# A change to a kernel

A Trainium2 kernel in raw Bass. Each change is traced through the code before it is run; then its result is given, and at the end why.

## The inputs

From the reference program:

~~~python
D_MODEL = 1024
BATCH = 1
SEQ = 512
DEPTH = 2
N_MIXERS = 2
N_SSD_LAYERS = (DEPTH + N_MIXERS - 1) // N_MIXERS
N_LRU_LAYERS = DEPTH // N_MIXERS
SSD_EXPAND = 2
SSD_D_INNER = SSD_EXPAND * D_MODEL
SSD_HEADDIM = 64
SSD_HEADS = SSD_D_INNER // SSD_HEADDIM
SSD_GROUPS = 4
SSD_HPG = SSD_HEADS // SSD_GROUPS
SSD_D_STATE = 128
SSD_CONV = 4
SSD_CHUNK = 128
SSD_CONV_DIM = SSD_D_INNER + 2 * SSD_GROUPS * SSD_D_STATE
SSD_IN_DIM = SSD_D_INNER + SSD_CONV_DIM + SSD_HEADS
LRU_WIDTH = 1280
LRU_HEADS = 10
LRU_BLOCK = LRU_WIDTH // LRU_HEADS
LRU_CONV = 4
LRU_C = 8.0
D_FF = 4 * D_MODEL
FFN_CONV = 3
EPS = 1e-6
N_EVEN = (DEPTH + 1) // 2
N_ODD = DEPTH // 2
HGRN_DIM = D_MODEL // 2
HGRN_HEAD_DIM = 128
HGRN_HEADS = HGRN_DIM // HGRN_HEAD_DIM
HGRN_CHUNK = 64
S5_DIM = D_MODEL - HGRN_DIM
S5_GROUP = 16
S5_GROUPS = S5_DIM // S5_GROUP
S5_STATE = 64
S5_DT_MIN = 1e-3
S5_DT_MAX = 1e-1
EVEN_IN = 4 * HGRN_DIM + S5_DIM
MLA_HEADS = 8
MLA_Q_RANK = 384
MLA_KV_RANK = 256
def setup_inputs(seed=0):
    out = dict(first_inputs(seed))
    for name, value in second_inputs(seed + 1).items():
        if name != "x":
            out[name + "_2"] = value
    return out
def setup_inputs(seed=0):
    import zlib
    import numpy as np
    out = dict(_drawn_inputs(seed))
    spreads = {}
    factors = {'ssd_conv_b': 3.292,
     'lru_b_gx': 8.0,
     'lru_b_ga': 8.0,
     'lru_b_out': 3.267,
     'ffn_conv_b': 3.815,
     'norm_mix_g_2': 6.161,
     'norm_ffn_g_2': 5.36,
     'final_norm_g_2': 8.309,
     'hgrn_lb_logits_2': 3.295,
     'hgrn_norm_g_2': 8.0,
     's5_a_re_2': 64.0,
     's5_a_im_2': 64.0,
     's5_log_dt_2': 64.0,
     's5_b_re_2': 64.0,
     's5_b_im_2': 64.0,
     's5_c_re_2': 64.0,
     's5_c_im_2': 64.0,
     's5_b_glu_2': 46.584,
     'mla_q_norm_g_2': 8.0,
     'mla_kv_norm_g_2': 8.0,
     'ffn_conv_b_2': 7.817}
    for name, (base, spread) in spreads.items():
        noise = np.random.default_rng([zlib.crc32(name.encode()), seed]).standard_normal(out[name].shape)
        drawn = base * np.exp(spread * noise) if base else spread * noise
        out[name] = __import__('jax').numpy.asarray(drawn.astype(out[name].dtype))
    for name, factor in factors.items():
        out[name] = (out[name] * factor).astype(out[name].dtype)
    return out
~~~

## The kernel

This version passes the check below. Parts that the changes do not touch are left out, as marked.

~~~python
import math
from contextlib import ExitStack
import numpy as np
import concourse.bass as bass
from concourse import mybir
from concourse.alu_op_type import AluOpType as ALU
ACT = mybir.ActivationFunctionType
F32 = mybir.dt.float32
F32R = mybir.dt.float32r
I32 = mybir.dt.int32
AX = mybir.AxisListType
P = 128
T = 512
# ... lines 14 to 21 left out
LRU_W = 1280
NL = LRU_W // P
# ... lines 24 to 30 left out
RING = 5
# ... lines 32 to 35 left out
COLUMNS = [
    ("mix_pre", 16), ("mix_post", 16), ("ffn_pre", 16), ("ffn_post", 16), ("mix_g2", 16), ("ffn_g2", 16),
    ("final_g", 8), ("ssd_conv", 24 * 5), ("ssd_d", 16), ("ssd_norm", 16), ("dt_bias", 1), ("a_log", 1),
    ("lru_bx", 10), ("lru_by", 10), ("lru_conv", 10 * 5), ("lru_bgx", 10), ("lru_bga", 10), ("lru_lam", 10),
    ("lru_bout", 8), ("ffn1_0", 32 * 8), ("ffn1_1", 32 * 8), ("ffn2_0", 22 * 4), ("ffn2_1", 22 * 4),
    ("lb", 8), ("hgrn_g", 4), ("s5_are", 16), ("s5_aim", 16), ("s5_logdt", 16), ("s5_d", 4), ("b_glu", 4),
    ("q_g", 3), ("kv_g", 2), ("freq", 1),
]
COL, _n = {}, 0
for _name, _w in COLUMNS:
    COL[_name] = _n
# ... lines 47 to 56 stand in the diff
    ("od_in", 7, 1024), ("uq", 6, 768), ("uk", 2, 1024), ("uv", 2, 1024), ("od_out", 8, 1024),
    ("f3_up0", 24, 1024), ("f3_dn0", 16, 768), ("f3_up1", 20, 1024), ("f3_dn1", 16, 640),
]
UNIT0, WIDTH, _n = {}, [], 0
for _name, _k, _w in SEGMENTS:
    UNIT0[_name] = _n
    WIDTH += [_w] * _k
    _n += _k
UNITS = _n
# ... lines 66 to 85 stand in the diff
            _n += 1
            if (_t + 1) % _p == 0:
                UNIT_END.append(_n)
    USED[_name] = list(_used)
assert len(UNIT_END) == UNITS
def wait(eng, sem, value):
    if not isinstance(value, int) or value > 0:
        eng.wait_ge(sem, value)
class Chain:
    def __init__(self, eng, sem, n=0):
        self.eng, self.sem, self.n = eng, sem, n
    def __call__(self, ins):
        ins.then_inc(self.sem, 1)
        self.n += 1
        return self.n
    def sync(self):
        self.eng.wait_ge(self.sem, self.n)
    def link(self, ins):
        self(ins)
        self.sync()
        return self.n
def build_program(nc, dram, out_dram):
    ctx = ExitStack()
    with ctx:
        KB = 1024
# ... lines 111 to 119 left out
        BIG, M_, H_ = place["big"], place["m"], place["h"]
        def at(name, offset, shape, dt=F32):
            return nc.alloc_sbuf_tensor_at(name, list(shape), dt, offset=offset)
# ... lines 123 to 133 left out
        raw = at("raw", place["raw"], [P, RING, 1024])
        whi = at("whi", place["whi"], [P, RING, 1024], F32R)
        wlo = at("wlo", place["raw"], [P, RING, 1024], F32R)
# ... lines 137 to 142 left out
        ipre = at("ipre", place["ipre"], [P, T])
# ... lines 144 to 156 left out
        dtT = at("dtT", M_ + 8 * KB, [32, T])
        csT = at("csT", M_ + 10 * KB, [32, T])
        nat = at("nat", M_ + 12 * KB, [P, 3, NC, 32])
        etot = at("etot", M_ + 12 * KB + 1536, [P, 32, NC])
        diag = at("diag", M_ + 14 * KB, [32, 32, NC])
        acol = at("acol", M_ + 14 * KB + 512, [32, 2])
        seg128 = at("seg128", M_ + 15 * KB, [32, 2])
# ... lines 164 to 179 stand in the diff
        ev = at("ev", BIG, [P, 20, T])
        lbv = at("lbv", M_ + 15 * KB, [P, 6, 4])
        seg64 = at("seg64", M_ + 12 * KB, [P, T])
        bcum = at("bcum", BIG + 40 * KB, [P, 4, T])
        kd = at("kd", BIG + 48 * KB, [P, 4, T])
# ... lines 185 to 228 left out
        stat = at("stat", SCR + 8 * KB, [P, 4, 32])
        bank = [ctx.enter_context(nc.psum_tensor(f"bank{b}", [P, T], F32)) for b in range(8)]
        def sem(name):
            return ctx.enter_context(nc.semaphore(name))
        w_in = [sem(f"w_in{s}") for s in range(RING)]
# ... lines 234 to 240 stand in the diff
        out_sem = sem("out_sem")
        n_sq, n_mm, n_rms, n_inv, n_t, n_hi, n_lo = (sem("n_" + s) for s in ("sq", "mm", "rms", "inv", "t", "hi", "lo"))
        s_sq, s_acc, s_mm, s_rms, s_inv = (sem("s_" + s) for s in ("sq", "acc", "mm", "rms", "inv"))
        p_hg, p_hi, p_lo, b_t, x_new = (sem("p_" + s) for s in ("hg", "high", "low", "t", "x"))
        def w(eng, s, v):
            wait(eng, s, v)
        def split_hi(u):
# ... lines 248 to 254 left out
            act.activation(whi[:, s, 0:WIDTH[u]], raw[:, s, 0:WIDTH[u]], ACT.Copy).then_inc(hi_done, 1)
        class Stage:
# ... lines 257 to 259 left out
            def bank(self, t):
                return bank[PLACE[self.name, t][0]]
            def free(self, t):
                return bank_free[PLACE[self.name, t][0]]
            def split_ahead(self, k):
                split_hi(self.u0 + k + RING)
            def unit_ready(self, eng, k):
                w(eng, done, UNIT_END[self.u0 + k])
            def tile_ready(self, eng, t):
                w(eng, done, self.part0 + (t + 1) * self.q)
            def pe_start(self, pe, t):
                b, n = PLACE[self.name, t]
                w(pe, bank_free[b], n)
            def freed(self, eng, t):
                b, n = PLACE[self.name, t]
                w(eng, bank_free[b], n + 1)
# ... lines 276 to 278 left out
            def pe_tile(self, pe, t, rhs, ready=None):
                self.pe_start(pe, t)
                out = self.bank(t)[:]
                kt = 0
                n = sum(self.ks)
                for q, blocks in enumerate(self.ks):
                    u = self.u0 + t * self.q + q
                    s = u % RING
                    w(pe, split_done, u + 1)
                    for b in range(blocks):
                        if ready is not None:
                            ready(kt)
                        hi, lo = rhs(kt)
                        wh, wl = whi[:, s, b * P:b * P + P], wlo[:, s, b * P:b * P + P]
                        pe.matmul(out, wh, hi, start=kt == 0, stop=False)
                        pe.matmul(out, wh, lo, start=False, stop=False)
                        last = pe.matmul(out, wl, hi, start=False, stop=kt == n - 1)
                        kt += 1
                    last.then_inc(done, 1)
        def pe_first(pe, tiles, rhs, ready):
            for st, t in tiles:
                st.pe_start(pe, t)
            n = sum(tiles[0][0].ks)
            q = b = 0
            for kt in range(n):
                ready(kt)
                hi, lo = rhs(kt)
                for st, t in tiles:
                    u = st.u0 + t * st.q + q
                    s = u % RING
                    w(pe, split_done, u + 1)
                    wh, wl = whi[:, s, b * P:b * P + P], wlo[:, s, b * P:b * P + P]
                    out = st.bank(t)[:]
                    pe.matmul(out, wh, hi, start=kt == 0, stop=False)
                    pe.matmul(out, wh, lo, start=False, stop=False)
                    last = pe.matmul(out, wl, hi, start=False, stop=kt == n - 1)
                    if kt == n - 1:
                        last.then_inc(done, st.q)
# ... lines 317 to 323 stand in the diff
        def col(name, k=0, n=1):
            c = COL[name] + k
            if isinstance(c, int):
                return cols[:, c:c + n]
            return cols[:, bass.ds(c, n)]
        class Norm:
            count = dict(sq=0, rms=0, t=0, hi=0)
# ... lines 331 to 341 left out
            def act(self, act, ready):
                for k in range(self.K):
                    ready(act, k)
                    w(act, n_mm, self.sq0 + k - 1)
                    act.activation(sqb[:, (self.sq0 + k) % 2, :], self.squared(k), ACT.Square).then_inc(n_sq, 1)
                w(act, n_mm, self.sq0 + self.K)
                w(act, n_inv, self.r0)
                act.activation(rms[:], bank[7][:], ACT.Sqrt, bias=eps[:], scale=1.0 / self.n).then_inc(n_rms, 1)
                if self.mode == "split":
                    for k in range(self.K):
                        w(act, n_t, self.t0 + k + 1)
                        act.activation(self.hi(k), ntmp[:, (self.t0 + k) % 2, :], ACT.Copy).then_inc(n_hi, 1)
# ... lines 354 to 358 left out
            def dve(self, dve):
# ... lines 360 to 363 left out
                def low(k):
                    w(dve, n_hi, self.h0 + k + 1)
                    dve.tensor_tensor(self.lo(k), ntmp[:, (self.t0 + k) % 2, :], self.hi(k).bitcast(F32),
                                      ALU.subtract).then_inc(n_lo, 1)
                for k in range(self.K):
# ... lines 369 to 373 left out
                    dst = self.src(k) if self.mode == "final" else ntmp[:, b, :]
# ... lines 375 to 392 left out
        class Stat:
# ... lines 394 to 397 left out
            def square(self, act, k, src):
# ... lines 399 to 404 left out
                act.activation(sqb[:, k % 2, :], src, ACT.Square).then_inc(s_sq, 1)
            def root(self, act):
                act.wait_ge(s_mm, self.i + 1)
                w(act, s_inv, self.i)
                act.activation(rms[:], bank[7][:], ACT.Sqrt, bias=eps[:], scale=1.0 / D).then_inc(s_rms, 1)
# ... lines 410 to 423 left out
            def invert(self, dve, dst):
                dve.wait_ge(s_rms, self.i + 1)
                dve.reciprocal(dst, rms[:]).then_inc(s_inv, 1)
# ... lines 427 to 442 left out
        class Pre:
# ... lines 444 to 448 left out
            def act_gain(self, act, k):
                w(act, p_lo, self.h0 + k - 1)
                act.activation(bank[4 + k % 2][:], xT[:, k, :], ACT.Copy, scale=self.gain(k)).then_inc(p_hg, 1)
            def act_split(self, act, k):
                act.wait_ge(p_hg, self.h0 + k + 1)
                act.activation(h_hi[:, k, :], bank[4 + k % 2][:], ACT.Copy).then_inc(p_hi, 1)
# ... lines 455 to 458 left out
            def dve_low(self, dve, k):
                dve.wait_ge(p_hi, self.h0 + k + 1)
                dve.tensor_tensor(h_lo[:, k, :], bank[4 + k % 2][:], h_hi[:, k, :].bitcast(F32),
                                  ALU.subtract).then_inc(p_lo, 1)
# ... lines 463 to 473 left out
            def pe_first(self, pe, tiles):
                pe_first(pe, tiles, rhs_h, lambda kt: self.lo_ready(pe, kt))
                self.stat.pe(pe)
# ... lines 477 to 492 left out
        class FFN:
# ... lines 494 to 516 left out
            def act(self, act, down=None):
                func = ACT.Gelu_apprx_tanh if self.kind == "gelu" else ACT.Silu
                for a in range(2):
                    up, dn, prev = self.up[a], self.dn[a], self.prev[a]
                    for j in range(self.pairs[a]):
# ... lines 522 to 525 left out
                        act.activation(bg[:], tg[:, e, :], ACT.Identity, bias=self.prm_col(j + prev, 3),
                                       scale=self.prm_col(j + prev, 2)).then_inc(self.tap, 1)
# ... lines 528 to 530 left out
                        if self.taps == 2:
                            act.wait_ge(self.u, i * 2 + 2)
                            act.activation(bv[:], tv[:, e, :], ACT.Identity, bias=self.prm_col(j + prev, 7),
                                           scale=self.prm_col(j + prev, 6)).then_inc(self.tap, 1)
# ... lines 535 to 542 left out
            def dve(self, dve, after=None):
                for a in range(2):
# ... lines 545 to 549 left out
                    def conv(dst, src, j, v):
                        n = self.v0 + (j + prev) * self.taps + v
                        dve.wait_ge(self.tap, n + 1)
                        dve.scalar_tensor_tensor(out=dst[:, 1:T], in0=src[:, 0:T - 1],
                                                 scalar=self.prm_col(j + prev, 4 * v + 1), in1=dst[:, 1:T],
                                                 op0=ALU.mult, op1=ALU.add).then_inc(self.c1, 1)
                        dve.wait_ge(self.c1, n + 1)
                        dve.scalar_tensor_tensor(out=dst[:, 2:T], in0=src[:, 0:T - 2],
                                                 scalar=self.prm_col(j + prev, 4 * v), in1=dst[:, 2:T],
                                                 op0=ALU.mult, op1=ALU.add).then_inc(self.cv, 1)
# ... lines 560 to 581 left out
                    for t in range(KD):
                        dn.tile_ready(dve, t)
                        dst = (xT if onto_x else mT)[:, t, :]
# ... lines 585 to 642 left out
        def ssd_pe(pe):
# ... lines 644 to 669 left out
            def z_blocks(n):
                for _, b in zip(range(n), z_next):
# ... lines 672 to 676 left out
                    hi, lo = rhs_h(kt)
                    wh, wl = whi[:, s, kt * P:kt * P + P], wlo[:, s, kt * P:kt * P + P]
# ... lines 679 to 742 left out
        def ssd_act(act, own):
# ... lines 744 to 756 left out
            for t in range(24):
                act.wait_ge(s_u, t + 1)
                act.activation(st.bank(t)[:], ctap[:, t % 2, :], ACT.Identity, bias=col("ssd_conv", t * 5 + 4),
                               scale=col("ssd_conv", t * 5 + 3)).then_inc(s_tap, 1)
# ... lines 761 to 774 left out
            for g in range(SSD_G):
                for q in range(4):
                    i = 4 * g + q
                    for e in range(2):
# ... lines 779 to 782 left out
                        act.activation(ec[:, e, :], bank[4 + e][:], ACT.Exp).then_inc(p_ec, 1)
                        act.wait_ge(p_min, h + 1)
                        act.activation(t1[:, e, :], t1[:, e, :], ACT.Exp).then_inc(p_E, 1)
# ... lines 786 to 793 left out
        def ssd_dve(dve, own):
# ... lines 795 to 798 left out
            dve.tensor_tensor(x, st.bank(0)[0:32, :], ipre[0:32, :], ALU.mult).then_inc(st.free(0), 1)
            st.freed(dve, 0)
            dve.engine_nop().then_inc(dt_dve, 1)
# ... lines 802 to 821 left out
            dve.tensor_tensor(dd[:, 1, :].rearrange("p (c l) -> p c l", c=NC), tot.broadcast_to((32, NC, P)), cs3,
                              ALU.subtract).then_inc(dt_dve, 1)
# ... lines 824 to 826 left out
            for t in range(24):
                b = st.bank(t)
                st.tile_ready(dve, t)
                dve.tensor_tensor(ctap[:, t % 2, :], b[:], ipre[:], ALU.mult).then_inc(s_u, 1)
# ... lines 831 to 849 left out
            def z_scale(i):
                zt.tile_ready(dve, i)
                dve.tensor_tensor(zt.bank(i)[:], zt.bank(i)[:], ipre[:], ALU.mult).then_inc(z_scaled, 1)
            def gate(i):
                dve.wait_ge(z_tanh, i + 1)
                dve.scalar_tensor_tensor(out=zr[:], in0=zr[:], scalar=1.0, in1=zt.bank(i)[:], op0=ALU.add,
                                         op1=ALU.mult).then_inc(zt.free(i), 1)
# ... lines 857 to 864 left out
            for g in range(SSD_G):
# ... lines 866 to 890 left out
                for q in range(4):
# ... lines 892 to 894 left out
                    for e in range(2):
# ... lines 896 to 898 left out
                        dve.tensor_tensor(t1[:, e, :].rearrange("p (c l) -> p c l", c=NC),
                                          bank[4 + e][:].rearrange("p (c l) -> p c l", c=NC),
                                          nat[:, 0, :, h:h + 1].broadcast_to((P, NC, P)), ALU.subtract).then_inc(p_sub, 1)
# ... lines 902 to 910 left out
                    if q:
                        evacuate(i - 1)
                        gate(i - 1)
                z_scale(4 * g + 3)
                evacuate(4 * g + 3)
                gate(4 * g + 3)
            for g in range(SSD_G):
                gnorms[g].dve(dve)
            so = stage["ssd_out"]
# ... lines 920 to 928 stand in the diff
        norm1 = pre("mix_pre", 1)
        post1 = post("mix_post", 1)
        ffn_pre1 = pre("ffn_pre", 1)
        ffn1 = FFN(1, (16, 16), "gelu", "ffn1_1", ffn_pre1)
        ffn_post1 = post("ffn_post", 1)
        def out_pe(pe, st, hi, lo, ready):
            def rhs(kt):
                return hi[:, kt, :], lo[:, kt, :]
# ... lines 937 to 960 stand in the diff
            lam = col("lru_lam", 0, NL)
            own.link(act.activation(lam8[:, 0, :], lam, ACT.Abs))
# ... lines 963 to 1006 stand in the diff
            lam = col("lru_lam", 0, NL)
            v0, u, v, ln = (lam8[:, n, :] for n in range(4))
            dve.wait_ge(l_lam, 1)
            dve.tensor_scalar(v, u, 1.0, None, ALU.add).then_inc(l_lam, 1)
            dve.wait_ge(l_lam, 3)
# ... lines 1012 to 1014 left out
            own.link(dve.tensor_tensor(ln, ln, v, ALU.mult))
            own.link(dve.tensor_scalar(v, u, -0.5, 1.0, ALU.mult, ALU.add))
            own.link(dve.tensor_tensor(v, v, u, ALU.mult))
            own.link(dve.tensor_tensor(ln, ln, v, ALU.max))
# ... lines 1019 to 1028 stand in the diff
                for n in (1, 2, 3):
                    ins = dve.scalar_tensor_tensor(out=xbr[:, j, n:T], in0=ltap[:, j % 2, 0:T - n],
                                                   scalar=col("lru_conv", 5 * j + 3 - n), in1=xbr[:, j, n:T],
                                                   op0=ALU.mult, op1=ALU.add)
                    if n < 3:
                        own.link(ins)
                    else:
# ... lines 1036 to 1075 stand in the diff
                dve.tensor_scalar(mT[:, t, :], so.bank(t)[:], col("lru_bout", t), None, ALU.add).then_inc(so.free(t), 1)
        e_u, e_lb, e_f, e_ln, e_b, e_eb, e_q, e_enb, e_kd, e_d, e_k2e, e_k2 = (
            sem("e_" + s) for s in ("scaled", "lb", "f", "ln", "b", "eb", "q", "enb", "kd", "d", "k2e", "k2"))
        e_tr, e_vn, e_at, e_am, e_ds, e_st, e_o, e_og = (sem("e_" + s) for s in ("tr", "vn", "at", "am", "ds", "st", "o", "og"))
        v_in, v_prm, v_exp, v_bb, v_ca, v_tr, v_wb, v_k0p, v_k0 = (
            sem("v_" + s) for s in ("in", "prm", "exp", "bb", "ca", "tr", "wb", "k0p", "k0"))
        v_bu, v_mm, v_v, v_ct, v_v0, v_w, v_om, v_s, v_y = (
            sem("v_" + s) for s in ("bu", "mm", "v", "ct", "v0", "w", "om", "s", "y"))
        pool_own = sem("pool_own")
        u_y, u_z, u_hi, u_lo, u_sg, u_o, u_ohi, u_olo = (sem("u_" + s) for s in ("y", "z", "hi", "lo", "sg", "o", "ohi", "olo"))
# ... lines 1086 to 1092 left out
        def even_pe(pe):
# ... lines 1094 to 1191 left out
            for t in range(4):
# ... lines 1193 to 1196 left out
                for kt in range(4):
                    if t == 0:
                        w(pe, u_lo, kt + 1)
                    wh, wl = (m[:, s, (b0 + kt) * P:(b0 + kt + 1) * P] for m in (whi, wlo))
# ... lines 1201 to 1203 left out
                last.then_inc(done, 1)
# ... lines 1205 to 1263 left out
        def even_dve(dve, own):
# ... lines 1265 to 1279 left out
            def scale(t):
# ... lines 1281 to 1381 left out
            def s5_body(m):
                first = m == 0
                for r in range(4):
# ... lines 1385 to 1411 left out
                    dve.tensor_tensor_scan(out=flat(sw[:, b]), data0=flat(magt[:, r]), data1=flat(sv[:, b]),
                                           initial=0.0, op0=ALU.mult, op1=ALU.add).then_inc(v_w, 1)
# ... lines 1414 to 1485 left out
        def s5_pool(pool):
# ... lines 1487 to 1500 left out
            first = [t[:, :, 0] for t in (cos, sin)]
# ... lines 1502 to 1542 left out
        SCALE = 192.0 ** -0.5
# ... lines 1544 to 1560 left out
        def small_stage_act(act, st, tiles, per_unit, dst, before=None):
# ... lines 1562 to 1628 left out
        def mla_act(act, own):
            st = stage["od_in"]
            act.dma_start(pos_i[:], dram["positions"].broadcast_to((P, T))).then_inc(a_pos, 16)
# ... lines 1632 to 1643 left out
            def high(h):
                act.wait_ge(a_o, NC * h + NC)
                act.activation(h_hi[:, h, :], bank[h % 2][:], ACT.Copy).then_inc(a_oh, 1)
            for n in range(NA + 2):
                if n < NA:
# ... lines 1649 to 1651 left out
                    act.activation(prb[:, n % 2, 0:L], bank[2 + n % 4][:, 0:L], ACT.Exp, bias=stat[:, 1, n:n + 1],
                                   scale=SCALE, accum_out=stat[:, 2, n:n + 1]).then_inc(a_p, 1)
                if 1 <= n <= NA:
# ... lines 1655 to 1657 left out
                    act.activation(prt[:, (n - 1) % 2, 0:L], bank[6 + (n - 1) % 2][:, 0:L], ACT.Copy).then_inc(a_pt, 1)
# ... lines 1659 to 1661 left out
        def mla_dve(dve, own):
# ... lines 1663 to 1668 left out
            dve.engine_nop().then_inc(a_ang, 1)
            norm3.stat.inverse_ready(dve)
            def scale(t):
                st.tile_ready(dve, t)
                dve.tensor_tensor(od[:, t, :], st.bank(t)[:], ipre[:], ALU.mult).then_inc(st.free(t), 1)
# ... lines 1674 to 1694 left out
            uq = stage["uq"]
# ... lines 1696 to 1704 left out
            dve.engine_nop().then_inc(a_kz, 1)
# ... lines 1706 to 1712 left out
            def low(h):
                dve.wait_ge(a_oh, h + 1)
                dve.tensor_tensor(h_lo[:, h, :], bank[h % 2][:], h_hi[:, h, :].bitcast(F32), ALU.subtract).then_inc(a_ol, 1)
# ... lines 1716 to 1727 left out
            residual_pre_dve(dve, stage["od_out"], ffn_pre3)
        block_ctx = ctx.enter_context(nc.Block())
        @block_ctx.sync
        def _(sp):
            def load(name, k):
# ... lines 1733 to 1739 stand in the diff
            load("ssd_xbc", 1)
            sp.dma_start(cols[:, NGAIN:NCOL], dram["columns"][:, NGAIN:NCOL]).then_inc(c_rest, 16)
            for k in range(2, 24):
                load("ssd_xbc", k)
            for name, units, width in SEGMENTS[2:]:
                for k in range(units):
                    load(name, k)
            for k in range(KD):
                sp.wait_ge(x_out, k + 1)
                sp.dma_start(out_dram[:, k, :], xT[:, k, :]).then_inc(out_sem, 16)
            sp.wait_ge(out_sem, 16 * KD)
        @block_ctx.gpsimd
        def _(pool):
# ... lines 1753 to 1773 left out
            def lows(first, end):
                for u in range(first, end):
                    s, n = u % RING, WIDTH[u]
                    pool.wait_ge(hi_done, u + 1)
                    pool.tensor_tensor(wlo[:, s, 0:n], raw[:, s, 0:n], whi[:, s, 0:n].bitcast(F32), ALU.subtract)\
                        .then_inc(split_done, 1)
                return end
            def squares(u, st, *stats):
                for j in range(6):
                    u = lows(u, min(st.u0 + st.q * (j + 2) + RING, UNITS))
                    stats[0].pool(pool, j)
                u = lows(u, min(st.u0 + st.q * KD + RING, UNITS))
                for stat in stats[1:]:
# ... lines 1787 to 1792 stand in the diff
                if j in (1, 3):
# ... lines 1794 to 1799 stand in the diff
            s5_pool(pool)
            u = residual_squares(pool, u, stage["ev_out"], ffn_pre2.stat, lows)
            u = squares(u, ffn2.dn[1], norm3.stat)
            u = residual_squares(pool, u, stage["od_out"], ffn_pre3.stat, lows)
            squares(u, ffn3.dn[1], final)
        @block_ctx.tensor
        def _(pe):
# ... lines 1807 to 1818 left out
        def _(act):
            own = Chain(act, act_own)
            for k in range(KD // 2):
                act.dma_start(xT[:, 2 * k:2 * k + 2, :], dram["x"][:, 2 * k:2 * k + 2, :]).then_inc(x_in[k], 16)
# ... lines 1823 to 1857 left out
        def _(dve):
# ... lines 1859 to 1881 left out
def _pack(wt, ks):
    K, N = wt.shape
    a, n, q = ks[0], N // P, len(ks)
    t = wt.reshape(q, a, P, n, P).transpose(3, 0, 2, 1, 4)
    return np.ascontiguousarray(t.reshape(n * q, P, a * P))
# ... lines 1887 to 1895 left out
def _layout(a):
    seg, c = {}, {}
    win = a["ssd_w_in"][0]
    seg["ssd_dt"] = _pack(np.tile(win[:, 5120:5152], (1, 4)), (8,))
# ... lines 1900 to 1902 left out
    for f in range(2):
        up = a["ffn_w_up"][f].reshape(D, 2, 32, P).transpose(0, 2, 1, 3)
        down = a["ffn_w_down"][f]
        for h in range(2):
            seg[f"f{f}_up{h}"] = _pack(up[:, 16 * h:16 * h + 16].reshape(D, -1), (8,))
            seg[f"f{f}_dn{h}"] = _pack(down[2048 * h:2048 * h + 2048], (8, 8))
        up2 = a["ffn_w_in_2"][f].reshape(D, 2, 22, P).transpose(0, 2, 1, 3)
        down2 = a["ffn_w_out_2"][f]
        for h, (lo, hi) in enumerate(((0, 12), (12, 22))):
            seg[f"f{f + 2}_up{h}"] = _pack(up2[:, lo:hi].reshape(D, -1), (8,))
            seg[f"f{f + 2}_dn{h}"] = _pack(down2[P * lo:P * hi], ((hi - lo) // 2,) * 2)
# ... lines 1914 to 1920 stand in the diff
    ein = a["even_w_in_2"][0].reshape(D, 5, 512)
    seg["ev_in"] = _pack(np.concatenate([ein[:, n] for n in (4, 1, 2, 0, 3)], axis=1), (8,))
    seg["glu"] = _group(_pack(a["s5_w_glu_2"][0], (4,)), 2)
    seg["ev_out"] = _pack(a["even_w_out_2"][0], (8,))
    oin = a["odd_w_in_2"][0]
    r1, r2 = oin[:, 640:672], oin[:, 672:704]
    seg["od_in"] = _pack(np.concatenate([oin[:, 0:640]] + [r1] * 4 + [r2] * 4, axis=1), (8,))
    uq = a["mla_w_uq_2"][0].reshape(384, 8, 192)
# ... lines 1929 to 1932 left out
    uv = ukv[:, :, 128:256].reshape(2, P, 2, 512).transpose(2, 1, 0, 3)
# ... lines 1934 to 1964 left out
        seg[name] = wide.reshape(P, 2, S5T, 32)
    return seg
def kernel(**inputs):
# ... lines 1968 to 1971 left out
    dram = {}
    for name, v in arrays.items():
        dram[name] = nc.dram_tensor(f"in_{name}", v.shape, mybir.dt.from_np(v.dtype), kind="ExternalInput").ap()
# ... lines 1975 to 1979 left out
~~~

## The check

Each version is built for the chip and then run in the instruction-level simulator with its race detector on. The run must end, and the outputs must be finite and agree with the reference within bounds. A version can fail by a data race, a semaphore race, a deadlock, NaN or inf, wrong values, a read of memory that it has not written, or a refusal by the build. The simulator fills memory that was never written with NaN and refuses most reads of bytes that still belong to an earlier tile.

## Change 1, to the kernel above

~~~diff
--- before.py
+++ after.py
@@ -47,10 +47,15 @@
     _n += _w
 NCOL = _n
 NGAIN = COL["final_g"]
+LRU_ORDER = [("lru_a", 5, 1024), ("lru_g0", 1, 512), ("lru_b", 2, 1024), ("lru_g1", 1, 512), ("lru_c", 2, 1024),
+             ("lru_g2", 1, 512), ("lru_d", 1, 1024), ("lru_g3", 1, 512), ("lru_e", 2, 1024), ("lru_g4", 1, 512),
+             ("lru_f", 8, 1024)]
+SOURCE = {"lru_a": ("lru_in", 0), "lru_b": ("lru_in", 5), "lru_c": ("lru_in", 7), "lru_d": ("lru_in", 9),
+          "lru_e": ("lru_in", 10), "lru_f": ("lru_in", 12), **{f"lru_g{g}": ("lru_gate", g) for g in range(5)}}
 SEGMENTS = [
     ("ssd_dt", 1, 1024), ("ssd_xbc", 24, 1024), ("ssd_z", 16, 1024), ("ssd_out", 16, 1024),
     ("f0_up0", 32, 1024), ("f0_dn0", 16, 1024), ("f0_up1", 32, 1024), ("f0_dn1", 16, 1024),
-    ("lru_in", 20, 1024), ("lru_gate", 5, 512), ("lru_out", 16, 640),
+    *LRU_ORDER, ("lru_out", 16, 640),
     ("f1_up0", 32, 1024), ("f1_dn0", 16, 1024), ("f1_up1", 32, 1024), ("f1_dn1", 16, 1024),
     ("ev_in", 20, 1024), ("glu", 2, 1024), ("ev_out", 8, 1024),
     ("f2_up0", 24, 1024), ("f2_dn0", 16, 768), ("f2_up1", 20, 1024), ("f2_dn1", 16, 640),
@@ -66,20 +71,23 @@
 TILES = [
     ("ssd_dt", 1, 1, 1), ("ssd_xbc", 24, 1, 1), ("ssd_z", 16, 1, 1), ("ssd_out", 8, 2, 1),
     ("f0_up0", 32, 1, 1), ("f0_dn0", 8, 2, 1), ("f0_up1", 32, 1, 1), ("f0_dn1", 8, 2, 1),
-    ("lru_in", 20, 1, 1), ("lru_gate", 20, 1, 4), ("lru_out", 8, 2, 1),
+    *((_n, 4, 1, 4) if _n[4] == "g" else (_n, _k, 1, 1) for _n, _k, _ in LRU_ORDER), ("lru_out", 8, 2, 1),
     ("f1_up0", 32, 1, 1), ("f1_dn0", 8, 2, 1), ("f1_up1", 32, 1, 1), ("f1_dn1", 8, 2, 1),
     ("ev_in", 20, 1, 1), ("glu", 4, 1, 2), ("ev_out", 8, 1, 1),
     ("f2_up0", 24, 1, 1), ("f2_dn0", 8, 2, 1), ("f2_up1", 20, 1, 1), ("f2_dn1", 8, 2, 1),
     ("od_in", 7, 1, 1), ("uq", 12, 1, 2), ("uk", 8, 1, 4), ("uv", 8, 1, 4), ("od_out", 8, 1, 1),
     ("f3_up0", 24, 1, 1), ("f3_dn0", 8, 2, 1), ("f3_up1", 20, 1, 1), ("f3_dn1", 8, 2, 1),
 ]
-WIDE = {"lru_in", "ev_in", "od_in", *(f"f{f}_up{a}" for f in range(4) for a in range(2))}
+WIDE = {"ev_in", "od_in", *(f"f{f}_up{a}" for f in range(4) for a in range(2))}
 PART0, UNIT_END, PLACE, USED = {}, [], {}, {}
+BANKS = {"ssd_dt": (3,), **{_name: range(6) for _name in WIDE}, **{f"lru_g{_g}": (4, 5, 6, 7) for _g in range(5)},
+         "lru_b": (1, 2), "lru_c": (3, 0), "lru_d": (1,), "lru_e": (2, 3)}
 _n, _used = 0, [0] * 8
 for _name, _k, _q, _p in TILES:
     PART0[_name] = _n
     for _t in range(_k):
-        _b = 3 if _name == "ssd_dt" else _t % (6 if _name in WIDE else 4)
+        _banks = BANKS.get(_name, range(4))
+        _b = _banks[_t % len(_banks)]
         PLACE[_name, _t] = _b, _used[_b]
         _used[_b] += 1
         for _ in range(_q):
@@ -164,16 +172,14 @@
         bn = at("bn", M_, [P, NC, P])
         ent = at("ent", M_ + 2 * KB, [P, 3, 512])
         xdd = at("xdd", M_ + 8 * KB, [P, 512])
-        xb_hi = at("xb_hi", BIG, [P, NL, T], F32R)
-        xb_lo = at("xb_lo", BIG + 20 * KB, [P, NL, T], F32R)
-        ybr = at("ybr", BIG + 40 * KB, [P, NL, T])
-        xbr = at("xbr", BIG + 60 * KB, [P, NL, T])
+        xb_hi = at("xb_hi", M_, [P, 3, T], F32R)
+        xb_lo = at("xb_lo", M_ + 6 * KB, [P, 3, T], F32R)
+        ga = at("ga", BIG, [P, NL, T])
+        lth = at("lth", BIG + 20 * KB, [P, NL, T])
+        xbr = at("xbr", BIG + 40 * KB, [P, NL, T])
+        ybr = at("ybr", BIG + 60 * KB, [P, NL, T])
         ltap = at("ltap", BIG + 80 * KB, [P, 2, T])
-        lcv = at("lcv", BIG + 84 * KB, [P, 2, T])
-        gx = at("gx", H_, [P, NL, T])
-        ga = at("ga", H_ + 20 * KB, [P, NL, T])
-        lth = at("lth", BIG, [P, NL, T])
-        lh = at("lh", BIG + 20 * KB, [P, NL, T])
+        lsq = at("lsq", BIG + 84 * KB, [P, 2, T])
         lo_hi = at("lo_hi", BIG, [P, NL, T], F32R)
         lo_lo = at("lo_lo", BIG + 40 * KB, [P, NL, T], F32R)
         lam8 = at("lam8", M_ + 15 * KB, [P, 4, NL])
@@ -234,7 +240,7 @@
         hi_done = sem("hi_done")
         split_done = sem("split_done")
         done = sem("done")
-        bank_free = [sem(f"bank_free{b}") for b in range(6)]
+        bank_free = [sem(f"bank_free{b}") for b in range(8)]
         c_in, c_rest = sem("c_in"), sem("c_rest")
         x_in = [sem(f"x_in{k}") for k in range(0, KD, 2)]
         consts = sem("consts")
@@ -317,7 +323,7 @@
                 b += 1
                 if b == tiles[0][0].ks[q]:
                     q, b = q + 1, 0
-        KS = {"ssd_out": (8, 8), "lru_out": (5, 5), "lru_gate": (1,), "glu": (4,), "uq": (3,), "uk": (2,), "uv": (2,),
+        KS = {"ssd_out": (8, 8), "lru_out": (5, 5), **{f"lru_g{g}": (1,) for g in range(5)}, "glu": (4,), "uq": (3,), "uk": (2,), "uv": (2,),
               "f0_dn0": (8, 8), "f0_dn1": (8, 8), "f1_dn0": (8, 8), "f1_dn1": (8, 8),
               "f2_dn0": (6, 6), "f2_dn1": (5, 5), "f3_dn0": (6, 6), "f3_dn1": (5, 5)}
         stage = {name: Stage(name, KS.get(name, (8,)), q, p) for name, _, q, p in TILES}
@@ -920,9 +926,9 @@
             for t in range(KD):
                 so.tile_ready(dve, t)
                 dve.tensor_copy(mT[:, t, :], so.bank(t)[:]).then_inc(so.free(t), 1)
-        l_u, l_x, l_c, l_hi, l_lo = (sem("l_" + s) for s in ("scaled", "x", "c", "hi", "lo"))
-        l_lam, l_a, l_q, l_s, l_h, l_ph, l_pl = (
-            sem("l_" + s) for s in ("lam", "a", "q", "s", "h", "prod_hi", "prod_lo"))
+        l_u, l_x, l_sg, l_c, l_hi, l_lo = (sem("l_" + s) for s in ("scaled", "x", "sg", "c", "hi", "lo"))
+        l_lam, l_a, l_sq, l_q, l_s, l_y, l_h, l_ph, l_pl = (
+            sem("l_" + s) for s in ("lam", "a", "a2", "q", "s", "y", "h", "prod_hi", "prod_lo"))
         ffn_pre0 = pre("ffn_pre", 0)
         ffn0 = FFN(0, (16, 16), "gelu", "ffn1_0", ffn_pre0)
         ffn_post0 = post("ffn_post", 0)
@@ -937,24 +943,36 @@
             pe_first(pe, [(st, 0), (st, 1)], rhs, ready)
             for t in range(2, KD):
                 st.pe_tile(pe, t, rhs)
+        l_in = [(stage[name], k) for name, n, _ in LRU_ORDER if name[4] != "g" for k in range(n)]
+        l_gate = [stage[f"lru_g{g}"] for g in range(5)]
         def lru_pe(pe):
-            st = stage["lru_in"]
-            norm1.pe_first(pe, [(st, t) for t in range(3)])
-            for t in range(3, 2 * NL):
-                st.pe_tile(pe, t, rhs_h)
-            st = stage["lru_gate"]
-            for t in range(2 * NL):
-                h, u = t // 2, t // 4
-                st.pe_start(pe, t)
-                s, b = (st.u0 + u) % RING, t % 4
-                if b == 0:
-                    pe.wait_ge(split_done, st.u0 + u + 1)
-                pe.wait_ge(l_lo, h + 1)
-                wh, wl = whi[:, s, b * P:b * P + P], wlo[:, s, b * P:b * P + P]
-                out = st.bank(t)[:]
-                pe.matmul(out, wh, xb_hi[:, h, :], start=True, stop=False)
-                pe.matmul(out, wh, xb_lo[:, h, :], start=False, stop=False)
-                pe.matmul(out, wl, xb_hi[:, h, :], start=False, stop=True).then_inc(done, 1)
+            def tiles(first, end):
+                for st, t in l_in[first:end]:
+                    st.pe_tile(pe, t, rhs_h)
+            def gates(g):
+                st = l_gate[g]
+                pe.wait_ge(split_done, st.u0 + 1)
+                for t in range(4):
+                    h, s = 2 * g + t // 2, st.u0 % RING
+                    st.pe_start(pe, t)
+                    pe.wait_ge(l_lo, h + 1)
+                    wh, wl = whi[:, s, t * P:t * P + P], wlo[:, s, t * P:t * P + P]
+                    out = st.bank(t)[:]
+                    pe.matmul(out, wh, xb_hi[:, h % 3, :], start=True, stop=False)
+                    pe.matmul(out, wh, xb_lo[:, h % 3, :], start=False, stop=False)
+                    pe.matmul(out, wl, xb_hi[:, h % 3, :], start=False, stop=True).then_inc(done, 1)
+            norm1.pe_first(pe, l_in[0:3])
+            tiles(3, 5)
+            gates(0)
+            tiles(5, 7)
+            gates(1)
+            tiles(7, 9)
+            gates(2)
+            tiles(9, 10)
+            gates(3)
+            tiles(10, 12)
+            gates(4)
+            tiles(12, 20)
             out_pe(pe, stage["lru_out"], lo_hi, lo_lo, lambda kt: pe.wait_ge(l_pl, kt + 1))
             post1.stat.pe(pe)
         def lru_act(act, own):
@@ -963,44 +981,91 @@
             act.activation(lam8[:, 1, :], lam8[:, 0, :], ACT.Exp, scale=-1.0).then_inc(l_lam, 1)
             act.wait_ge(l_lam, 2)
             act.activation(lam8[:, 3, :], lam8[:, 2, :], ACT.Ln).then_inc(l_lam, 1)
-            st = stage["lru_in"]
-            for t in range(2 * NL):
-                act.wait_ge(l_u, t + 1)
-                b = st.bank(t)[:]
-                if t < NL:
-                    act.activation(ybr[:, t, :], b, ACT.Gelu_apprx_tanh, bias=col("lru_by", t)).then_inc(st.free(t), 1)
-                else:
-                    j = t - NL
-                    w(act, l_x, j - 1)
-                    act.activation(ltap[:, j % 2, :], b, ACT.Identity, bias=col("lru_bx", j)).then_inc(st.free(t), 1)
-                    if j >= 2:
-                        act.wait_ge(l_x, j - 1)
-                        act.activation(xb_hi[:, j - 2, :], xbr[:, j - 2, :], ACT.Copy).then_inc(l_hi, 1)
+            def high_x(j):
+                act.wait_ge(l_x, j + 1)
+                if j >= 3:
+                    l_gate[(j - 3) // 2].tile_ready(act, 2 * ((j - 3) % 2) + 1)
+                act.activation(xb_hi[:, j % 3, :], xbr[:, j, :], ACT.Copy).then_inc(l_hi, 1)
+            def sigmoids(g):
+                st = l_gate[g]
+                for t in range(4):
+                    h, b = 2 * g + t // 2, st.bank(t)[:]
+                    st.tile_ready(act, t)
+                    if t % 2 == 0:
+                        act.activation(b, b, ACT.Sigmoid, bias=col("lru_bgx", h)).then_inc(l_sg, 1)
+                    else:
+                        act.activation(ga[:, h, :], b, ACT.Sigmoid, bias=col("lru_bga", h)).then_inc(st.free(t), 1)
+                st.split_ahead(0)
+            def in_ahead(n):
+                st, t = l_in[n]
                 st.split_ahead(t)
-            for j in (NL - 2, NL - 1):
-                act.wait_ge(l_x, j + 1)
-                act.activation(xb_hi[:, j, :], xbr[:, j, :], ACT.Copy).then_inc(l_hi, 1)
-            st = stage["lru_gate"]
-            for t in range(2 * NL):
-                h = t // 2
-                st.tile_ready(act, t)
-                dst, bias = (gx, "lru_bgx") if t % 2 == 0 else (ga, "lru_bga")
-                act.activation(dst[:, h, :], st.bank(t)[:], ACT.Sigmoid, bias=col(bias, h)).then_inc(st.free(t), 1)
-                if t % 4 == 3:
-                    st.split_ahead(t // 4)
-            act.wait_ge(l_lam, 4)
-            for k in range(NL):
+            def decay(k):
+                l_gate[k // 2].freed(act, 2 * (k % 2) + 1)
                 own.link(act.activation(lth[:, k, :], ga[:, k, :], ACT.Tanh, scale=lam8[:, 1, k:k + 1]))
-                own.link(act.activation(ga[:, k, :], ga[:, k, :], ACT.Exp, scale=lam8[:, 0, k:k + 1]))
-                act.activation(lh[:, k, :], ga[:, k, :], ACT.Square).then_inc(l_a, 1)
-            for k in range(NL):
+                act.activation(ga[:, k, :], ga[:, k, :], ACT.Exp, scale=lam8[:, 0, k:k + 1]).then_inc(l_a, 1)
+            def root(k):
                 act.wait_ge(l_q, k + 1)
                 act.activation(lth[:, k, :], lth[:, k, :], ACT.Sqrt).then_inc(l_s, 1)
-                if k >= 1:
-                    act.wait_ge(l_h, k)
-                    act.activation(lo_hi[:, k - 1, :], lh[:, k - 1, :], ACT.Copy).then_inc(l_ph, 1)
-            act.wait_ge(l_h, NL)
-            act.activation(lo_hi[:, NL - 1, :], lh[:, NL - 1, :], ACT.Copy).then_inc(l_ph, 1)
+            def gelu(k):
+                act.wait_ge(l_u, NL + k + 1)
+                act.activation(ybr[:, k, :], ybr[:, k, :], ACT.Gelu_apprx_tanh, bias=col("lru_by", k)).then_inc(l_y, 1)
+            def high(k):
+                act.wait_ge(l_h, k + 1)
+                act.activation(lo_hi[:, k, :], lth[:, k, :], ACT.Copy).then_inc(l_ph, 1)
+            for j in range(NL):
+                st, t = l_in[j]
+                act.wait_ge(l_u, j + 1)
+                w(act, l_x, j - 1)
+                act.activation(ltap[:, j % 2, :], st.bank(t)[:], ACT.Identity, bias=col("lru_bx", j)).then_inc(st.free(t), 1)
+                in_ahead(j)
+                if j in (5, 7, 9):
+                    sigmoids(j // 2 - 2)
+                if j >= 2:
+                    high_x(j - 2)
+            sigmoids(3)
+            high_x(NL - 2)
+            high_x(NL - 1)
+            act.wait_ge(l_lam, 4)
+            for k in range(3):
+                decay(k)
+            in_ahead(10)
+            for k in range(3, 6):
+                decay(k)
+            in_ahead(11)
+            sigmoids(4)
+            decay(6)
+            decay(7)
+            in_ahead(12)
+            decay(8)
+            decay(9)
+            for k in range(3):
+                root(k)
+            in_ahead(13)
+            for k in range(3, NL):
+                root(k)
+            in_ahead(14)
+            for k in range(5):
+                gelu(k)
+            in_ahead(15)
+            high(0)
+            high(1)
+            gelu(5)
+            in_ahead(16)
+            high(2)
+            high(3)
+            gelu(6)
+            in_ahead(17)
+            high(4)
+            high(5)
+            gelu(7)
+            in_ahead(18)
+            high(6)
+            high(7)
+            gelu(8)
+            in_ahead(19)
+            gelu(9)
+            high(8)
+            high(9)
             squares_behind(act, stage["lru_out"], post1.stat, in_m)
             post1.stat.root(act)
         def lru_dve(dve, own):
@@ -1019,10 +1084,21 @@
             own.link(dve.scalar_tensor_tensor(out=v, in0=lam, scalar=0.0, in1=ln, op0=ALU.min, op1=ALU.subtract))
             own.link(dve.tensor_scalar(v0, v, 8.0, None, ALU.mult))
             dve.tensor_scalar(u, v, -8.0, None, ALU.mult).then_inc(l_lam, 1)
-            st = stage["lru_in"]
             norm1.stat.inverse_ready(dve)
+            def scale_x(j):
+                st, t = l_in[j]
+                b = st.bank(t)[:]
+                st.tile_ready(dve, t)
+                dve.tensor_tensor(b, b, ipre[:], ALU.mult).then_inc(l_u, 1)
+            def scale_y(k):
+                st, t = l_in[NL + k]
+                st.tile_ready(dve, t)
+                dve.tensor_tensor(ybr[:, k, :], st.bank(t)[:], ipre[:], ALU.mult).then_inc(st.free(t), 1)
+                st.freed(dve, t)
+                dve.engine_nop().then_inc(l_u, 1)
             def conv(j):
-                st.freed(dve, NL + j)
+                st, t = l_in[j]
+                st.freed(dve, t)
                 src, cv = ltap[:, j % 2, :], xbr[:, j, :]
                 own.link(dve.tensor_scalar(cv, src, col("lru_conv", 5 * j + 3), col("lru_conv", 5 * j + 4), ALU.mult,
                                            ALU.add))
@@ -1036,40 +1112,78 @@
                         ins.then_inc(l_x, 1)
             def low_x(j):
                 dve.wait_ge(l_hi, j + 1)
-                dve.tensor_tensor(xb_lo[:, j, :], xbr[:, j, :], xb_hi[:, j, :].bitcast(F32), ALU.subtract).then_inc(l_lo, 1)
-            for t in range(2 * NL):
-                b = st.bank(t)[:]
-                st.tile_ready(dve, t)
-                dve.tensor_tensor(b, b, ipre[:], ALU.mult).then_inc(l_u, 1)
-                if t > NL:
-                    conv(t - NL - 1)
-                if t > NL + 1:
-                    low_x(t - NL - 2)
+                dve.tensor_tensor(xb_lo[:, j % 3, :], xbr[:, j, :], xb_hi[:, j % 3, :].bitcast(F32),
+                                  ALU.subtract).then_inc(l_lo, 1)
+            def gated(g):
+                st = l_gate[g]
+                for e in range(2):
+                    k = 2 * g + e
+                    dve.wait_ge(l_sg, k + 1)
+                    dve.wait_ge(l_lo, k + 1)
+                    dve.tensor_tensor(xbr[:, k, :], st.bank(2 * e)[:], xbr[:, k, :], ALU.mult).then_inc(st.free(2 * e), 1)
+            def one_minus(k):
+                dve.wait_ge(l_sq, k + 1)
+                dve.scalar_tensor_tensor(out=lth[:, k, :], in0=lsq[:, k % 2, :], scalar=1.0, in1=lth[:, k, :], op0=ALU.add,
+                                         op1=ALU.mult).then_inc(l_q, 1)
+            def scan(k):
+                dve.wait_ge(l_s, k + 1)
+                l_gate[k // 2].freed(dve, 2 * (k % 2))
+                own.link(dve.tensor_tensor(xbr[:, k, :], xbr[:, k, :], lth[:, k, :], ALU.mult))
+                own.link(dve.tensor_tensor_scan(out=lth[:, k, :], data0=ga[:, k, :], data1=xbr[:, k, :], initial=0.0,
+                                                op0=ALU.mult, op1=ALU.add))
+            def product(k):
+                dve.wait_ge(l_y, k + 1)
+                dve.tensor_tensor(lth[:, k, :], lth[:, k, :], ybr[:, k, :], ALU.mult).then_inc(l_h, 1)
+            for j in range(NL):
+                scale_x(j)
+                if j >= 1:
+                    conv(j - 1)
+                if j >= 2:
+                    low_x(j - 2)
+                if j in (5, 7, 9):
+                    gated(j // 2 - 2)
             conv(NL - 1)
             low_x(NL - 2)
             low_x(NL - 1)
-            for k in range(NL):
-                gate = stage["lru_gate"]
-                gate.freed(dve, 2 * k)
-                dve.tensor_tensor(gx[:, k, :], gx[:, k, :], xbr[:, k, :], ALU.mult).then_inc(l_c, 1)
-            for k in range(NL):
-                dve.wait_ge(l_a, k + 1)
-                dve.scalar_tensor_tensor(out=lth[:, k, :], in0=lh[:, k, :], scalar=1.0, in1=lth[:, k, :], op0=ALU.add,
-                                         op1=ALU.mult).then_inc(l_q, 1)
-            for k in range(NL):
-                dve.wait_ge(l_s, k + 1)
-                w(dve, l_c, k + 1)
-                own.link(dve.tensor_tensor(gx[:, k, :], gx[:, k, :], lth[:, k, :], ALU.mult))
-                own.link(dve.tensor_tensor_scan(out=lh[:, k, :], data0=ga[:, k, :], data1=gx[:, k, :], initial=0.0,
-                                                op0=ALU.mult, op1=ALU.add))
-                dve.tensor_tensor(lh[:, k, :], lh[:, k, :], ybr[:, k, :], ALU.mult).then_inc(l_h, 1)
-                if k >= 1:
-                    dve.wait_ge(l_ph, k)
-                    dve.tensor_tensor(lo_lo[:, k - 1, :], lh[:, k - 1, :], lo_hi[:, k - 1, :].bitcast(F32),
-                                      ALU.subtract).then_inc(l_pl, 1)
-            dve.wait_ge(l_ph, NL)
-            dve.tensor_tensor(lo_lo[:, NL - 1, :], lh[:, NL - 1, :], lo_hi[:, NL - 1, :].bitcast(F32),
-                              ALU.subtract).then_inc(l_pl, 1)
+            gated(3)
+            for k in range(3):
+                one_minus(k)
+            scale_y(0)
+            for k in range(3, 6):
+                one_minus(k)
+            scale_y(1)
+            gated(4)
+            one_minus(6)
+            one_minus(7)
+            scale_y(2)
+            one_minus(8)
+            one_minus(9)
+            scan(0)
+            scale_y(3)
+            scan(1)
+            scan(2)
+            scale_y(4)
+            for k in range(3):
+                product(k)
+            scan(3)
+            scale_y(5)
+            product(3)
+            scan(4)
+            product(4)
+            scale_y(6)
+            scan(5)
+            product(5)
+            scan(6)
+            scale_y(7)
+            product(6)
+            scan(7)
+            product(7)
+            scale_y(8)
+            scan(8)
+            product(8)
+            scan(9)
+            scale_y(9)
+            product(9)
             so = stage["lru_out"]
             for t in range(KD):
                 so.tile_ready(dve, t)
@@ -1733,7 +1847,8 @@
                 u = UNIT0[name] + k
                 if u >= RING:
                     sp.wait_ge(done, UNIT_END[u - RING])
-                sp.dma_start(raw[:, u % RING, 0:WIDTH[u]], dram[name][k]).then_inc(w_in[u % RING], 16)
+                array, first = SOURCE.get(name, (name, 0))
+                sp.dma_start(raw[:, u % RING, 0:WIDTH[u]], dram[array][first + k]).then_inc(w_in[u % RING], 16)
             sp.dma_start(cols[:, 0:NGAIN], dram["columns"][:, 0:NGAIN]).then_inc(c_in, 16)
             load("ssd_dt", 0)
             load("ssd_xbc", 0)
@@ -1787,6 +1902,16 @@
                     for j in range(6):
                         stat.pool(pool, j)
                 return u
+            def lru_squares(first, end):
+                for k in range(first, end):
+                    pool.wait_ge(l_a, k + 1)
+                    w(pool, l_q, k - 1)
+                    pool.tensor_tensor(lsq[:, k % 2, :], ga[:, k, :], ga[:, k, :], ALU.mult).then_inc(l_sq, 1)
+            def lru_lows(first, end):
+                for k in range(first, end):
+                    pool.wait_ge(l_ph, k + 1)
+                    pool.tensor_tensor(lo_lo[:, k, :], lth[:, k, :], lo_hi[:, k, :].bitcast(F32), ALU.subtract)\
+                        .then_inc(l_pl, 1)
             u = lows(0, 3)
             for j in range(6):
                 norm0.stat.pool(pool, j)
@@ -1794,6 +1919,24 @@
                     u = lows(u, u + 1)
             u = squares(u, stage["ssd_out"], post0.stat, ffn_pre0.stat)
             u = squares(u, ffn0.dn[1], ffn_post0.stat, norm1.stat)
+            u = lows(u, l_in[10][0].u0 + RING)
+            lru_squares(0, 3)
+            u = lows(u, u + 1)
+            lru_squares(3, 6)
+            u = lows(u, u + 2)
+            lru_squares(6, 8)
+            u = lows(u, u + 1)
+            lru_squares(8, 10)
+            u = lows(u, u + 3)
+            lru_lows(0, 2)
+            u = lows(u, u + 1)
+            lru_lows(2, 4)
+            u = lows(u, u + 1)
+            lru_lows(4, 6)
+            u = lows(u, u + 1)
+            lru_lows(6, 8)
+            u = lows(u, u + 1)
+            lru_lows(8, 10)
             u = squares(u, stage["lru_out"], post1.stat, ffn_pre1.stat)
             u = squares(u, ffn1.dn[1], ffn_post1.stat, norm2.stat)
             u = lows(u, UNIT0["glu"] + RING)
@@ -1914,7 +2057,8 @@
         t = _taps(a["ffn_conv_w"][f], a["ffn_conv_b"][f]).reshape(P, 2, 32, 4).transpose(0, 2, 1, 3)
         c[f"ffn1_{f}"] = t.reshape(P, -1)
         c[f"ffn2_{f}"] = _taps(a["ffn_conv_w_2"][f], a["ffn_conv_b_2"][f]).reshape(P, -1)
-    seg["lru_in"] = _pack(a["lru_w_in"][0], (8,))
+    lin = a["lru_w_in"][0]
+    seg["lru_in"] = _pack(np.concatenate([lin[:, LRU_W:], lin[:, 0:LRU_W]], axis=1), (8,))
     gates = np.stack([a["lru_w_gx"][0], a["lru_w_ga"][0]], axis=1).reshape(20, P, P)
     seg["lru_gate"] = _group(gates, 4)
     seg["lru_out"] = _pack(a["lru_w_out"][0], (5, 5))
~~~

### Trace

1. Hunks in order.
   - `LRU_ORDER`/`SOURCE`/`SEGMENTS`: the 25 LRU units are reordered, gates between inputs.
   - `TILES`/`WIDE`/`BANKS`/`PLACE`: LRU inputs on banks 0-3, gates on 4-7.
   - Buffers: `xb_hi`, `xb_lo` become 3-slot rings at `M_`; `ga`, `lth`, `xbr`, `ybr`, `lsq` sit in `BIG`.
   - `bank_free` grows from 6 to 8. `KS` names five gate stages.
   - New semaphores `l_sg`, `l_sq`, `l_y`.
   - `lru_pe`: inputs and gates interleaved. `lru_act`: new order of splits, sigmoids, decays, roots and gelus. `lru_dve`: new order of scaling, convolution, gating, scan and product.
   - SP `load`: source array looked up. Pool: `lru_squares`, `lru_lows`, and `lows` cut into pieces. `_layout`: x columns packed before y.

2. Units, with L the first LRU unit: `lru_a` L..L+4 (x0-x4), `lru_g0` L+5, `lru_b` L+6,7 (x5,x6), `lru_g1` L+8, `lru_c` L+9,10 (x7,x8), `lru_g2` L+11, `lru_d` L+12 (x9), `lru_g3` L+13, `lru_e` L+14,15 (y0,y1), `lru_g4` L+16, `lru_f` L+17..24 (y2-y9). The total is 25, as with 20+5 before. `SOURCE` starts 0,5,7,9,10,12 agree with 5,2,2,1,2,8, and the packed x columns come first, so x0-x9 then y0-y9 is right.

3. Banks. `lru_a` takes 0,1,2,3,0; `lru_b` 1,2; `lru_c` 3,0; `lru_d` 1; `lru_e` 2,3; `lru_f` 0,1,2,3 repeating. Each gate stage takes 4,5,6,7. Is bank 7 shared with the norm statistic? Gate 0 waits `l_lo`, which follows `norm1.stat.inverse_ready(dve)` on VectorE and then the x chain, so the root's read of bank 7 is past. Closed by `pe.wait_ge(l_lo, h + 1)`.

4. The `xb` ring. `high_x(3)` overwrites slot 0, last read by gate tiles 0 and 1. It waits `l_gate[0].tile_ready(act, 1)`; for j=4 tile 3 of g0; for j=9, h=6, tile 1 of g3. TensorE completes matmuls in program order, so the odd tile covers the even one. `low_x(3)` waits `l_hi` 4, issued after the same wait. The ring is ordered. `xb_lo` ends at `M_`+12 KB, below `lam8` at `M_`+15 KB.

5. Does the x phase deadlock? `gates(0)` needs `l_lo` 2, from `low_x(1)` in trip j=3, before x5 is needed. `gates(1)` needs `l_lo` 4, from `low_x(3)` in trip 5, which follows ScalarE's `sigmoids(0)` and `high_x(3)`. x7 follows gates(1), and trip 7 is where it is used. No cycle.

6. The weight splits. ScalarE bumps one counter: `act.activation(whi[:, s, ...], raw[:, s, ...], ACT.Copy).then_inc(hi_done, 1)`. Pool takes units strictly in order: `pool.wait_ge(hi_done, u + 1)`. So `hi_done >= u+1` means unit u is split only if ScalarE splits in unit order. Is that order kept? `split_ahead(k)` splits `self.u0 + k + RING`, with RING 5.
   - Trips j=0..4: `in_ahead(j)` splits L+5..L+9. In order.
   - Trip j=5: `in_ahead(j)` comes before `if j in (5, 7, 9): sigmoids(j // 2 - 2)`. x5 is unit L+6, so `in_ahead(5)` splits L+11. Then `sigmoids(0)` ends in `st.split_ahead(0)` with u0 = L+5, splitting L+10.
   - j=6: L+12. j=7: L+14, then `sigmoids(1)` gives L+13. j=8: L+15. j=9: L+17, then `sigmoids(2)` gives L+16. `sigmoids(3)` gives L+18.
   - Afterwards: 10→L+19, 11→L+20, `sigmoids(4)`→L+21, 12→L+22, up to 19→L+29. In order again.
   The order is therefore broken at three places, first at L+11 before L+10.

7. What does the first swap do? Before trip 5, units through L+9 give `hi_done` = L+10. The split of L+11 raises it to L+11. Pool, within `u = lows(u, l_in[10][0].u0 + RING)`, waits for unit L+10 on exactly `hi_done >= L+11` and is released. Slot (L+10)%5 then holds in `whi` the split of unit L+5, gate 0. ScalarE still has four sigmoids to run before the split of L+10. Pool executes `tensor_tensor(wlo[:, s, 0:n], raw[:, s, 0:n], whi[...].bitcast(F32), ALU.subtract)`.

8. Does anything else order the two? Pool's printed `lows` has no `w_in` wait and no wait on the particular unit. `wlo` is placed at `place["raw"]`, the same bytes as `raw`. Thus Pool reads `whi` of L+10 while ScalarE will write it, and Pool writes `wlo` over `raw` while ScalarE will read it. The Pool queue's earlier work was L+9, which says nothing about L+10. The later PE wait `split_done >= L+11` comes after Pool's instruction and cannot help. The Trainium skill's overview says engines run in parallel and synchronise only through semaphores, so this pair is unordered on memory.

9. Could the omitted lines 248-254 in `split_hi` repair the order? They precede a body-level activation indexed by `u` itself, and the counter step follows that activation; a wait there on w_in or `done` could delay ScalarE but could not hold Pool back from reading `whi` early. The lines are not shown, and a hidden builder assertion is not assumed.

10. Does the swap itself block? The DMA of L+11 waits `UNIT_END[L+6]`, x5 done, which trip 5 already has through `l_u` 6. The DMA of L+10 waits gate 0, which TensorE runs before x5. Both loads can finish, so ScalarE is not stuck. Nor is the order of DMA completion any help to Pool against ScalarE's later split of L+10.

11. Remaining places, briefly. `decay(k)` writes `ga` after the odd gate bank was freed. `lru_squares` waits `l_a` k+1 and for ring reuse `l_q` k-1; `one_minus(k)` waits `l_sq` k+1, and `lth` was written before `l_a` through `own.link`. `scan(k)` waits `l_s` and the even gate bank's free, which covers the gated `xbr`. `lo_hi` replaces `ga[k]` after `l_h`, past the scan; `lo_lo` replaces `xbr[k]` likewise. Pool's operands are all SBUF. VectorE's `gated` has one PSUM input. These close.

12. Pool's later pieces: `lows` to L+18, then L+19, L+20-21, L+22, L+23-25, and single units L+26..L+29. ScalarE supplies L+25 in `in_ahead(15)` before `high(0)`, and L+26 in `in_ahead(16)` after `high(1)`. No cycle appears. y6 needs bank 0 freed by `scale_y(2)`, which precedes the scans.

13. Ranking. The certain fault is the split order in trips 5, 7 and 9: `hi_done` releases Pool for L+10 on the strength of L+11's split, leaving Pool's accesses to `whi` and `raw`/`wlo` unordered against ScalarE's. Wrong weights for x8 would follow, but the race detector should meet the overlapping accesses first. The forecast is a data race in the weight ring, first at unit L+10.

Verdict before the run: it fails with a data race (chance of passing: 5 in 100).

### Result

The version read memory that it had not written, or went out of bounds.

~~~text
RuntimeError: Attempt to read data for sbuf tensor raw_60 (id: 17) accessed memory that's potentially conflicting with
  - wlo_62 (line 130, 
~~~

## Trying a fix

Steps 6 and 7 found this fault: L+11, L+14 and L+17 are split before L+10, L+13 and L+16, so Pool goes early. The message names a read of `raw_60` (id 17) conflicting with `wlo_62`, which shares its bytes; "line 130" belongs to `wlo_62`, and the text is cut there.

~~~diff
--- before.py
+++ after.py
@@ -1018,7 +1018,7 @@
                 w(act, l_x, j - 1)
                 act.activation(ltap[:, j % 2, :], st.bank(t)[:], ACT.Identity, bias=col("lru_bx", j)).then_inc(st.free(t), 1)
-                in_ahead(j)
                 if j in (5, 7, 9):
                     sigmoids(j // 2 - 2)
+                in_ahead(j)
                 if j >= 2:
                     high_x(j - 2)
~~~

Trips 5, 7 and 9 now split L+10, L+11; L+13, L+14; L+16, L+17, and trips 6 and 8 supply L+12 and L+15, so `hi_done` again names the unit Pool takes. TensorE runs each gate stage before that trip's input, so the earlier sigmoids close no cycle. The number of splits is unchanged. What remains is a second fault hidden behind the first, such as a reused buffer in `BIG` or `M_` whose earlier readers stand on left-out lines. Chance of passing: 82 in 100.

The patched version passed the check.

The run confirms that ascending unit order lets this version pass; it was not run on a chip. The patch cures the fault. It gives up splitting L+11, L+14 and L+17 ahead of the sigmoids of gates 0, 1 and 2. The later printed splits already ascend, so no other place needs mending. No second fault appeared in the check.

## Why change 1 failed

The deciding rule comes from the code: `hi_done` counts splits, so it identifies a unit only if splits run in unit order. Before the change, the printed ScalarE loops split `lru_in` and then `lru_gate` in unit order, which protected these lines.

A chip could be harmed too (not run): on the likely schedule both halves of the weight would be computed from wrong bytes, and the Trainium skill's overview calls unsynchronised concurrent access to the same memory a real hazard.

The trace in hindsight. Step 13 went wrong: "the race detector should meet the overlapping accesses first". It assumed, without checking, that the detector speaks before the check on bytes belonging to another tensor. Steps 7 and 8 already held what was needed: `wlo` lies on `raw`, Pool is released early, and ScalarE still has four sigmoids before it reads `raw`. The check refuses most reads of bytes that belong to another tensor, and on the likely schedule this read meets that refusal. The printed message is cut before it names the reading instruction, so that ScalarE made the refused read is inferred.

The cause in steps 6 to 8 stands, and the patched version's pass agrees with it. Step 8 lists the two accesses but never follows ownership after Pool's write. Step 9 rightly finds that a wait inside `split_hi` could not hold Pool back.

To carry over. When weight units are reordered under one counting semaphore, list the producer's units trip by trip and check, at each count the consumer waits for, that the unit it takes next is among those counted. Where the consumer waits one count per unit, as Pool does here, the two orders must be the same. Where the consumer's output aliases the producer's input, follow a premature write to the next read under the old name before choosing between a race and an ownership error.
